# A change to a kernel

A Trainium2 kernel in raw Bass. Each change is traced through the code before it is run; then its result is given, and at the end why.

## The inputs

From the reference program:

~~~python
D_MODEL = 1024
BATCH = 1
SEQ = 512
DEPTH = 2
N_A_LAYERS = DEPTH // 2
N_B_LAYERS = DEPTH - N_A_LAYERS
EPS = 1e-5
N_MOD = 9
D_FF = 2816
FFN_HALF = 0.5
SSM_EXPAND = 2
D_INNER = SSM_EXPAND * D_MODEL
SSM_HEADDIM = 64
SSM_HEADS = D_INNER // SSM_HEADDIM
SSM_GROUPS = 8
SSM_STATE = 128
CONV_WIDTH = 4
CHUNK = 128
CONV_DIM = D_INNER + 2 * SSM_GROUPS * SSM_STATE
IN_PROJ_DIM = D_INNER + CONV_DIM + SSM_HEADS
ATT_HEADS = 16
KV_HEADS = 4
HEAD_DIM = 64
WINDOW = 128
kernel_name = "yoco_mamba2_swa_sink_macaron_adaln"
_drawn_inputs = setup_inputs
def setup_inputs(seed: int = 0) -> dict:
    key = jax.random.key(seed)
    ks = jax.random.split(key, 32)
    f32 = jnp.float32
    nrm = lambda k, shape, s: jax.random.normal(k, shape, f32) * s
    D = D_MODEL
    dt0 = jnp.exp(jax.random.uniform(ks[10], (N_A_LAYERS, SSM_HEADS), f32,
                                     np.log(1e-3), np.log(1e-1)))
    dt_bias = dt0 + jnp.log(-jnp.expm1(-dt0))
    return {
        "x": nrm(ks[0], (BATCH, SEQ, D), 1.0),
        "c": nrm(ks[1], (BATCH, D), 1.0),
        "ffn_norm_w": 1.0 + nrm(ks[2], (DEPTH, 2, D), 0.02),
        "ffn_w_gu": nrm(ks[3], (DEPTH, 2, D, 2 * D_FF), D ** -0.5),
        "ffn_w_down": nrm(ks[4], (DEPTH, 2, D_FF, D), D_FF ** -0.5),
        "mod_w": nrm(ks[5], (DEPTH, D, N_MOD * D), 0.5 * D ** -0.5),
        "mod_b": nrm(ks[6], (DEPTH, N_MOD * D), 0.02),
        "mix_norm_w": 1.0 + nrm(ks[7], (DEPTH, D), 0.02),
        "ssm_w_in": nrm(ks[8], (N_A_LAYERS, D, IN_PROJ_DIM), D ** -0.5),
        "ssm_conv_w": nrm(ks[9], (N_A_LAYERS, CONV_WIDTH, CONV_DIM), CONV_WIDTH ** -0.5),
        "ssm_conv_b": nrm(ks[11], (N_A_LAYERS, CONV_DIM), 0.02),
        "ssm_dt_bias": dt_bias,
        "ssm_a_log": jnp.log(jax.random.uniform(ks[12], (N_A_LAYERS, SSM_HEADS), f32, 1.0, 16.0)),
        "ssm_d": 1.0 + nrm(ks[13], (N_A_LAYERS, SSM_HEADS), 0.1),
        "ssm_norm_w": 1.0 + nrm(ks[14], (N_A_LAYERS, D_INNER), 0.02),
        "ssm_w_out": nrm(ks[15], (N_A_LAYERS, D_INNER, D), D_INNER ** -0.5),
        "kv_norm_w": 1.0 + nrm(ks[16], (D,), 0.02),
        "kv_mod_w": nrm(ks[17], (D, 2 * D), 0.5 * D ** -0.5),
        "kv_mod_b": nrm(ks[18], (2 * D,), 0.02),
        "w_kv": nrm(ks[19], (D, 2 * KV_HEADS * HEAD_DIM), D ** -0.5),
        "b_kv": nrm(ks[20], (2 * KV_HEADS * HEAD_DIM,), 0.02),
        "attn_w_q": nrm(ks[21], (N_B_LAYERS, D, ATT_HEADS * HEAD_DIM), D ** -0.5),
        "attn_b_q": nrm(ks[22], (N_B_LAYERS, ATT_HEADS * HEAD_DIM), 0.02),
        "attn_sinks": nrm(ks[23], (N_B_LAYERS, ATT_HEADS), 0.5),
        "attn_w_o": nrm(ks[24], (N_B_LAYERS, ATT_HEADS * HEAD_DIM, D), (ATT_HEADS * HEAD_DIM) ** -0.5),
        "attn_b_o": nrm(ks[25], (N_B_LAYERS, D), 0.02),
        "final_norm_w": 1.0 + nrm(ks[26], (D,), 0.02),
    }
def setup_inputs(seed=0):
    import zlib
    import numpy as np
    out = dict(_drawn_inputs(seed))
    spreads = {}
    factors = {'ffn_norm_w': 8.0,
     'mix_norm_w': 6.58,
     'ssm_conv_b': 21.217,
     'ssm_d': 200.0,
     'ssm_norm_w': 26.613,
     'kv_norm_w': 21.356,
     'kv_mod_b': 8.0,
     'b_kv': 64.0,
     'attn_b_q': 8.0,
     'attn_sinks': 200.0,
     'attn_b_o': 64.0,
     'final_norm_w': 23.397}
    for name, (base, spread) in spreads.items():
        noise = np.random.default_rng([zlib.crc32(name.encode()), seed]).standard_normal(out[name].shape)
        drawn = base * np.exp(spread * noise) if base else spread * noise
        out[name] = __import__('jax').numpy.asarray(drawn.astype(out[name].dtype))
    for name, factor in factors.items():
        out[name] = (out[name] * factor).astype(out[name].dtype)
    return out
~~~

## The kernel

This version passes the check below. Parts that the changes do not touch are left out, as marked.

~~~python
from contextlib import ExitStack
import concourse.bass as bass
from concourse import mybir
F32 = mybir.dt.float32
F32R = mybir.dt.float32r
ALU = mybir.AluOpType
ACT = mybir.ActivationFunctionType
AX = mybir.AxisListType
P = 128
D = 1024
T = 512
DT = D // P
FF = 2816
FT = FF // P
DIN = 2048
HEADS, GROUPS, HPG, HDIM = 32, 8, 4, 64
NCH = T // P
# ... lines 18 to 20 left out
RING = 4
ONE = 1
SLAB = 8 * P
GU_SLABS = 2 * FT
DOWN_SPJ = 3
FFN_SLABS = GU_SLABS + DOWN_SPJ * DT
IN_SLABS = 6 * GROUPS
OUT_SLABS = 2 * DT
KV_SLABS = 4
Q_SLABS = DT
O_SLABS = DT
S_FFN0 = 0
S_IN = S_FFN0 + FFN_SLABS
S_OUT = S_IN + IN_SLABS
S_FFN1 = S_OUT + OUT_SLABS
S_KV = S_FFN1 + FFN_SLABS
S_FFN2 = S_KV + KV_SLABS
S_Q = S_FFN2 + FFN_SLABS
S_O = S_Q + Q_SLABS
# ... lines 40 to 42 left out
 M_SH1B, M_SC1B, M_G1B, M_SHMB, M_SCMB, M_GMB, M_SH2B, M_SC2B, M_G2B) = range(20)
NMOD = 20
# ... lines 45 to 48 left out
COLS = {}
# ... lines 50 to 53 left out
    COLS[_name] = (_at, _at + _n)
    _at += _n
NCOLS = _at
# ... lines 57 to 61 left out
def trunk(nc, w_stream, w_mod, w_dt, x_in, c_in, cols_in, ssm_cols_in, ssm_rows_in, att_rows_in, out):
    ctx = ExitStack()
    with ctx:
        def sem(name):
            return ctx.enter_context(nc.semaphore(name))
# ... lines 67 to 69 left out
        eps = sb(ctx, "eps", [P, 1])
        spare = sb(ctx, "spare", [P, 17])
        cols = sb(ctx, "cols", [P, NCOLS])
        mod = sb(ctx, "mod", [P, NMOD, DT])
        scale_col = sb(ctx, "scale_col", [P, DT])
# ... lines 75 to 78 left out
        h_hi = sb(ctx, "h_hi", [P, DT, T], F32R)
        h_lo = sb(ctx, "h_lo", [P, DT, T], F32R)
# ... lines 81 to 83 left out
        tmp = sb(ctx, "tmp", [P, 2, T])
        sumsq = sb(ctx, "sumsq", [P, T])
        rstd = sb(ctx, "rstd", [P, T])
# ... lines 87 to 97 left out
        with ExitStack() as s:
            y_hi = sb(s, "y_hi", [P, 16, T], F32R)
            y_lo = sb(s, "y_lo", [P, 16, T], F32R)
# ... lines 101 to 109 left out
                after = sb(r, "after", [P, P])
# ... lines 111 to 130 left out
        with ExitStack() as s:
            k_all = sb(s, "k_all", [P, 2, T])
            v_all = sb(s, "v_all", [P, NCH, KV * HDIM])
            with ExitStack() as r:
                sb(r, "gap", [P, 2 * D])
                hkv_hi = sb(r, "hkv_hi", [P, DT, T], F32R)
                hkv_lo = sb(r, "hkv_lo", [P, DT, T], F32R)
            q_all = sb(s, "q_all", [P, DT, T])
            q_cur = sb(s, "q_cur", [P, 2, T])
            o_hi = sb(s, "o_hi", [P, DT, T], F32R)
            o_lo = sb(s, "o_lo", [P, DT, T], F32R)
# ... lines 142 to 150 left out
        bank = [ctx.enter_context(nc.psum_tensor(f"bank{i}", [P, T], F32)) for i in range(8)]
        raw_loaded = [sem(f"raw_loaded{i}") for i in range(RING)]
        w_hi, w_lo, slab_used = sem("w_hi"), sem("w_lo"), sem("slab_used")
# ... lines 154 to 164 left out
        t_ready, h_hi_ready, h_lo_ready = sem("t_ready"), sem("h_hi_ready"), sem("h_lo_ready")
        silu_done, a_ready, a_hi_ready, a_lo_ready = (
            sem("silu_done"), sem("a_ready"), sem("a_hi_ready"), sem("a_lo_ready"))
        out_ready, out_stored = sem("out_ready"), sem("out_stored")
        block = ctx.enter_context(nc.Block())
        def load_slab(sp, n, slot):
            sp.wait_ge(w_lo, n - RING + 1)
            sp.dma_start(raw[:, slot, :], w_stream[n]).then_inc(raw_loaded[slot], 16)
        def prep_hi(act, b4, l, width=SLAB):
            s = l % RING
            act.wait_ge(raw_loaded[s], 16 * (b4 + l // RING) + 16)
            act.wait_ge(slab_used, 4 * b4 + l + 1)
            nc.scalar.activation(w_hi_sb[:, s, 0:width], raw[:, s, 0:width], ACT.Copy).then_inc(w_hi, 1)
        def prep_lo(dve, b4, l, width=SLAB):
            s = l % RING
            dve.wait_ge(w_hi, 4 * b4 + l + 1)
            nc.vector.tensor_tensor(w_lo_sb[:, s, 0:width], raw[:, s, 0:width], w_hi_sb[:, s, 0:width],
                                    ALU.subtract).then_inc(w_lo, 1)
# ... lines 183 to 186 left out
        def use_slab(pe, b4, l, ps, m_hi, m_lo, k0=0, tiles=8, ktiles=8, ready=None):
            s = l % RING
            pe.wait_ge(w_lo, 4 * b4 + l + 1)
            for k in range(tiles):
                if ready is not None:
                    ready(k0 + k)
                w = slice(k * P, (k + 1) * P)
                mm = product3(ps, w_hi_sb[:, s, w], w_lo_sb[:, s, w], m_hi[:, k0 + k, :], m_lo[:, k0 + k, :],
                              k0 + k == 0, k0 + k == ktiles - 1)
            mm.then_inc(slab_used, 1)
        half = (slice(0, T // 2), slice(T // 2, T))
        h_before = (0, 8, 24, 40, 56, 64, 80)
        def x_before(st):
# ... lines 200 to 207 stand in the diff
                for q in range(2):
                    s = l + q
                    if k == 0:
                        pe.wait_ge(w_lo, 4 * b4 + s + 1)
                    mm = product3(banks[q][:, half[hf]], w_hi_sb[:, s, w], w_lo_sb[:, s, w],
                                  m_hi[:, k, half[hf]], m_lo[:, k, half[hf]], k == 0, k == 7)
                    if k == 7 and hf == 1:
                        mm.then_inc(slab_used, 1)
        def use_pair(pe, b4, l, banks, m_hi, m_lo, ready=None):
            for k in range(8):
# ... lines 218 to 220 left out
                for q in range(2):
                    s = (l + q) % RING
                    if k == 0:
                        pe.wait_ge(w_lo, 4 * b4 + l + q + 1)
                    mm = product3(banks[q][:, :], w_hi_sb[:, s, w], w_lo_sb[:, s, w], m_hi[:, k, :], m_lo[:, k, :],
                                  k == 0, k == 7)
                    if k == 7:
                        mm.then_inc(slab_used, 1)
# ... lines 229 to 237 left out
        def mod_collect(dve, v):
            dve.wait_ge(mod_step, 8 * v + 8)
            b = cols[:, COLS["modb"][0]:COLS["modb"][1]].rearrange("p (v j) -> p v j", j=DT)
            nc.vector.tensor_tensor(mod[:, v, :], mod[:, v, :], b[:, v, :], ALU.add).then_inc(mod_col, 1)
        def load_mod(sp, m, slot, first=False):
            if not first:
                sp.wait_ge(mod_step, m - 1)
            sp.dma_start(mod_raw[:, slot, :], w_mod[m]).then_inc(mod_loaded[slot], 16)
        def square(act, st, j):
            act.wait_ge(x_ready, x_before(st) + j + 1)
            nc.scalar.activation(tmp[:, 0, :], x[:, j, :], ACT.Square).then_inc(sq_ready, 1)
        def square_half(act, st, hf):
            act.wait_ge(x_ready, x_before(st) + 8 + hf)
            nc.scalar.activation(tmp[:, 0, half[hf]], x[:, DT - 1, half[hf]], ACT.Square).then_inc(sq_ready, 1)
        def clear_sum(dve):
            nc.vector.memset(sumsq[:, :], 0.0)
            nc.vector.memset(tmp[:, 0, :], 0.0).then_inc(ss_step, 1)
        def add_square(dve, st, j):
            dve.wait_ge(sq_ready, ONE + x_before(st) + j)
            dve.wait_ge(ss_step, 9 * (st - 1) + j + 1)
            nc.vector.tensor_tensor(sumsq[:, :], sumsq[:, :], tmp[:, 0, :], ALU.add).then_inc(ss_step, 1)
        def stat_tensor(pe, st, hf):
            pe.wait_ge(ss_step, 9 * st)
            if hf == 1:
                pe.wait_ge(rs_step, rs_before(st) + 1)
            nc.tensor.matmul(bank[6][:, half[hf]], ones[:, :], sumsq[:, half[hf]], start=True, stop=False)
            pe.wait_ge(sq_ready, ONE + x_before(st) + 8 + hf)
            nc.tensor.matmul(bank[6][:, half[hf]], ones[:, :], tmp[:, 0, half[hf]], start=False,
                             stop=True).then_inc(stat_done, 1)
# ... lines 267 to 273 stand in the diff
            nc.scalar.activation(rstd[:, at], rstd[:, at], ACT.Exp, scale=-0.5).then_inc(rs_step, 1)
# ... lines 275 to 292 stand in the diff
                if between is not None:
                    between(j)
            rest(DT - 1)
        def norm_scalar(act, hs, sh, hi, hf=None, between=None):
            at = slice(0, T) if hf is None else half[hf]
# ... lines 298 to 327 stand in the diff
            nc.vector.scalar_tensor_tensor(x[:, DT - 1, half[hf]], ps[:, half[hf]], gate, x[:, DT - 1, half[hf]],
                                           ALU.mult, ALU.add).then_inc(x_ready, 1)
        def widths(l, spj):
            return 6 * P if spj == DOWN_SPJ and l % spj == spj - 1 else SLAB
        def last_tile_tensor(pe, n, spj, ps, m_hi, m_lo, ktiles, st, stat_after):
            for hf in range(2):
                for s in range(spj):
                    r = (n + s) % RING
                    if hf == 0:
                        pe.wait_ge(w_lo, n + s + 1)
                    for k in range(8 * s, min(8 * s + 8, ktiles)):
                        w = slice((k - 8 * s) * P, (k - 8 * s + 1) * P)
                        mm = product3(ps[hf][:, half[hf]], w_hi_sb[:, r, w], w_lo_sb[:, r, w],
                                      m_hi[:, k, half[hf]], m_lo[:, k, half[hf]], k == 0, k == ktiles - 1)
                        if hf == 1 and k == stat_after:
                            stat_tensor(pe, st, 0)
                    if hf == 1:
                        mm.then_inc(slab_used, 1)
                if hf == 0:
                    mm.then_inc(half_done, 1)
        def project_tensor(pe, n0, ktiles, spj, m_hi, m_lo, ready, st, stat_after):
            for j in range(DT - 1):
                if spj == 1 and j > 1:
                    pe.wait_ge(x_ready, x_before(st) + j - 1)
                for s in range(spj):
                    use_slab(pe, n0 // 4, j * spj + s, bank[4 + j % 2][:, :], m_hi, m_lo, 8 * s,
                             min(8, ktiles - 8 * s), ktiles, ready if j == 0 else None)
# ... lines 355 to 392 stand in the diff
                        mod_block(dve, v, k)
                    if j % 2 == 1:
                        mod_collect(dve, v)
                add_square(dve, st, j)
                if j < DT - 1:
                    dve.wait_ge(slab_used, RING + n0 + (j + 1) * spj)
                    nc.vector.scalar_tensor_tensor(x[:, j, :], bank[4 + j % 2][:, :], gate(j), x[:, j, :],
                                                   ALU.mult, ALU.add).then_inc(x_ready, 1)
# ... lines 401 to 408 stand in the diff
            turns = FT // 2
            if mod0 is None:
                if halved:
                    turn(0, None, 0, True)
# ... lines 413 to 422 left out
        def down_mod(mod0):
            return None if mod0 is None else mod0 + MOD_GU
        def ffn_tensor(pe, k, n0, hs, st, mod0=None, halved=False):
            def turn(i, v, part, first=False):
                b4 = n0 // 4 + i
                ready = lambda j: pe.wait_ge(h_lo_ready, h_before[hs] + j + 1)
# ... lines 429 to 444 stand in the diff
                def preps(u):
                    prep_hi(act, b4, 2 * u + 2)
                    prep_hi(act, b4, 2 * u + 3)
                def leave(u):
                    f = 2 * i + u
                    act.wait_ge(slab_used, RING + 4 * b4 + 2 * u + 1)
                    act.wait_ge(a_ready, ONE + FT * k + f)
                    nc.scalar.activation(tmp[:, 0, :], bank[2 * u][:, :], ACT.Silu).then_inc(silu_done, 1)
                    act.wait_ge(a_ready, ONE + FT * k + f + 1)
                    nc.scalar.activation(a_hi[:, f, :], tmp[:, 1, :],
                                         ACT.Copy).then_inc(a_hi_ready, 1)
                if first:
                    preps(1)
                    leave(0)
                    leave(1)
                else:
                    preps(0)
# ... lines 462 to 467 stand in the diff
            def turn(i, v, part, first=False):
                b4 = n0 // 4 + i
                def blocks(u):
                    if v is not None:
                        for q in range(2):
                            mod_block(dve, v, 4 * part + 2 * u + q)
                def preps(u, with_blocks):
                    for q in range(2):
                        if with_blocks and v is not None:
                            mod_block(dve, v, 4 * part + 2 * u + q)
                        prep_lo(dve, b4, 2 * u + 2 + q)
                def leave(u):
                    f = 2 * i + u
                    dve.wait_ge(silu_done, FT * k + f + 1)
                    dve.wait_ge(slab_used, RING + 4 * b4 + 2 * u + 2)
                    dve.wait_ge(a_lo_ready, ONE + FT * k + f)
                    nc.vector.tensor_tensor(tmp[:, 1, :], tmp[:, 0, :], bank[2 * u + 1][:, :],
                                            ALU.mult).then_inc(a_ready, 1)
                    dve.wait_ge(a_hi_ready, FT * k + f + 1)
                    nc.vector.tensor_tensor(a_lo[:, f, :], tmp[:, 1, :], a_hi[:, f, :],
                                            ALU.subtract).then_inc(a_lo_ready, 1)
                if first:
# ... lines 490 to 497 stand in the diff
                    preps(1, True)
                    leave(1)
                if part == 1:
# ... lines 501 to 503 left out
            nc.vector.tensor_scalar(gate_col[:, :], mod[:, g, :], 0.5, None, ALU.mult).then_inc(col_step, 1)
            dve.wait_ge(col_step, cols_before + 1)
            project_vector(dve, n0 + GU_SLABS, DOWN_SPJ, lambda j: gate_col[:, j:j + 1], st, last, down_mod(mod0))
# ... lines 507 to 521 left out
        def scan_a_tensor(pe, g, pp, c):
# ... lines 523 to 529 left out
            for n, (tri, ready) in enumerate(((after_r, seg_ready), (ones_r, sum_ready))):
# ... lines 531 to 533 left out
                mm.then_inc(ready, 1)
# ... lines 535 to 547 left out
            mm.then_inc(y_done, 1)
            if c < NCH - 1:
                nc.tensor.matmul(bank[7][:, 0:HPG * HDIM], b_tok[:, :], x_dec[:, :, :].rearrange("p h d -> p (h d)"),
                                 start=True, stop=True).then_inc(st_done, 1)
# ... lines 552 to 559 stand in the diff
            for k in range(DT):
                mm = product3(bank[4][0:HEADS, :], wdt_hi[:, k, :], wdt_lo[:, k, :], h_hi[:, k, :], h_lo[:, k, :],
                              k == 0, k == DT - 1)
            mm.then_inc(dtp_done, 1)
            pe.wait_ge(soft_act, 1)
            pe.wait_ge(ssm_consts, 6)
            for c in range(NCH):
                mm = nc.tensor.transpose(bank[5][:, c * HEADS:(c + 1) * HEADS], rstd[0:HEADS, chunk[c]],
# ... lines 568 to 573 left out
            def group(i, pp, last=False):
                g = 2 * i + pp
                b4 = n4 + 1 + 3 * i
# ... lines 577 to 587 left out
                for c in range(NCH):
                    if c and not last:
                        slab(c + 1)
                    if c in (1, 2) and last:
                        pe.wait_ge(z_read, 2 * g + c)
                        pe.wait_ge(y_lo_ready, ONE + 8)
# ... lines 594 to 608 left out
            for j in range(2):
                use_slab(pe, S_OUT // 4, 2 + j, bank[j][:, :], y_hi, y_lo, 8, 8, 16,
                         lambda f: pe.wait_ge(y_lo_ready, ONE + f + 1))
            for j in range(2, DT - 1):
                pe.wait_ge(x_ready, x_before(2) + j - 1)
# ... lines 614 to 620 stand in the diff
            return v[:, g, t, tap:tap + 1]
        def conv_tile(pp, t):
            return xs[:, pp, t, :] if t < 2 else bc[:, pp, t - 2, :]
        def conv_scalar(act, g, pp, t, used, ps):
            act.wait_ge(slab_used, used)
            nc.scalar.activation(conv_tile(pp, t), ps, ACT.Identity, bias=conv_cols(g, t, 4),
# ... lines 627 to 639 left out
        def ssm_scalar(act):
            n4 = S_IN // 4
# ... lines 642 to 648 left out
            nc.scalar.activation(rstd[0:HEADS, :], bank[4][0:HEADS, :], ACT.Copy).then_inc(soft_act, 1)
# ... lines 650 to 661 left out
            def group(i, pp, last=False):
                g = 2 * i + pp
                b4 = n4 + 1 + 3 * i
                used = RING + 4 * b4 + 6 * pp
                def z_copy(t):
                    act.wait_ge(slab_used, used + t + 1)
                    if t == 0:
                        act.wait_ge(gstat_done, ONE + g)
# ... lines 670 to 694 left out
                for t in range(2):
                    act.wait_ge(gate_step, 4 * g + 2 * t + 2)
                    nc.scalar.activation(zs[:, t, :], tmp[:, t, :], ACT.Square).then_inc(gsq_ready, 1)
# ... lines 698 to 700 left out
                act.wait_ge(gstat_done, ONE + g + 1)
# ... lines 702 to 704 left out
                nc.scalar.activation(rstd[:, :], rstd[:, :], ACT.Exp, scale=-0.5).then_inc(grs_step, 1)
                for t in range(2):
                    act.wait_ge(yn_ready, 2 * g + t + 1)
                    nc.scalar.activation(y_hi[:, 2 * g + t, :], tmp[:, t, :], ACT.Copy).then_inc(y_hi_ready, 1)
# ... lines 709 to 723 left out
        def ssm_vector(dve):
            n4 = S_IN // 4
# ... lines 726 to 739 left out
            bias = ssm_rows[:, 0:HEADS].unsqueeze(1).broadcast_to([P, NCH, HEADS])
# ... lines 741 to 776 left out
            def group(i, pp, last=False):
                g = 2 * i + pp
                b4 = n4 + 1 + 3 * i
# ... lines 780 to 831 left out
                dve.wait_ge(y_lo_ready, ONE + 2 * g)
                for t in range(2):
# ... lines 834 to 837 left out
                    nc.vector.tensor_tensor(tmp[:, t, :], tmp[:, t, :], zs[:, t, :], ALU.mult).then_inc(gate_step, 1)
# ... lines 839 to 842 left out
                for t in range(2):
                    dve.wait_ge(gate_step, 4 * g + 2 * t + 2)
                    nc.vector.scalar_tensor_tensor(tmp[:, t, :], tmp[:, t, :],
                                                   ssm_cols[:, bass.ds(2 * g + (SSM_CONV + 16 + t), 1)],
                                                   rstd[:, :], ALU.mult, ALU.mult).then_inc(yn_ready, 1)
# ... lines 848 to 857 left out
            dve.wait_ge(y_lo_ready, ONE + 16)
            clear_sum(dve)
            for j in range(DT):
# ... lines 861 to 866 left out
                if j < DT - 1:
                    dve.wait_ge(slab_used, RING + S_OUT + (3 + j if j < 2 else 2 * j + 2))
                    nc.vector.scalar_tensor_tensor(x[:, j, :], bank[j % 2][:, :], mod[:, M_GMA, j:j + 1], x[:, j, :],
                                                   ALU.mult, ALU.add).then_inc(x_ready, 1)
                else:
                    dve.wait_ge(half_done, 2)
                    update_half(dve, bank[1], mod[:, M_GMA, j:j + 1], 0)
        k_ready, v_ready = sem("k_ready"), sem("v_ready")
        def kv_tensor(pe):
# ... lines 876 to 884 stand in the diff
                    for k in range(DT):
                        w = slice(k * P, (k + 1) * P)
                        mm = product3(bank[2 + hf][:, o], hkv_hi[:, k, chunk[c]], hkv_lo[:, k, chunk[c]],
                                      w_hi_sb[:, 2:4, w], w_lo_sb[:, 2:4, w], k == 0, k == DT - 1)
# ... lines 889 to 908 stand in the diff
                                        att_rows[:, 0:KV * HDIM].unsqueeze(1).broadcast_to([P, 2, KV * HDIM]),
                                        ALU.add).then_inc(v_ready, 1)
        att_consts, bq_ready, q_ready, gb_step = sem("att_consts"), sem("bq_ready"), sem("q_ready"), sem("gb_step")
# ... lines 912 to 914 left out
        pt_ready, o_done, o_hi_ready, o_lo_ready = (
            sem("pt_ready"), sem("o_done"), sem("o_hi_ready"), sem("o_lo_ready"))
        def att_tensor(pe):
# ... lines 918 to 926 stand in the diff
            pe.wait_ge(att_consts, 6)
            def scores(kt, n):
                tt, half = n // 2, n % 2
# ... lines 930 to 932 left out
                if half == 0:
                    pe.wait_ge(q_cur_ready, 4 * kt + tt + 1)
                pe.wait_ge(masked, ONE + 2 * (u - 1 if n > 1 else 8 * kt))
# ... lines 936 to 942 left out
            def turn(kt, n):
                half = n % 2
# ... lines 945 to 953 left out
            def values(kt, n):
                tt, half = n // 2, n % 2
# ... lines 956 to 959 left out
                if half == 0:
                    pe.wait_ge(o_lo_ready, ONE + 4 * kt + max(tt - 1, 0))
# ... lines 962 to 968 left out
            with pe.Fori(0, 2) as kt:
                for n in range(3):
                    scores(kt, n)
                for n in range(8):
                    turn(kt, n)
# ... lines 974 to 980 stand in the diff
                if u < 3:
                    prep_hi(act, S_Q // 4, 2 * u + 4)
                    prep_hi(act, S_Q // 4, 2 * u + 5)
                for t in range(2 * u, 2 * u + 2):
                    act.wait_ge(slab_used, RING + S_Q + t + 1)
                    nc.scalar.activation(q_all[:, t, :], bank[t % 4][:, :], ACT.Identity,
                                         bias=bq8[:, t:t + 1], scale=HDIM ** -0.5).then_inc(q_ready, 1)
            act.wait_ge(q_ready, ONE + 8)
            def copy_q(kt, tt):
                if tt >= 2:
                    act.wait_ge(scored, ONE + 2 * (8 * kt + 2 * tt - 2))
                else:
                    act.wait_ge(scored, ONE + 16 * kt)
# ... lines 994 to 1002 left out
            def turned(kt, n):
                lo = P if n % 2 == 0 else 0
                for ab in range(2):
                    act.wait_ge(probs_turned, 2 * (8 * kt + n) + ab + 1)
                    nc.scalar.activation(probs_t[:, ab, :, :].rearrange("p n q -> p (n q)")[:, lo:],
                                         bank[4 + ab][:, lo:], ACT.Copy).then_inc(pt_ready, 1)
            def output_hi(kt, tt):
                act.wait_ge(o_done, ONE + 8 * kt + 2 * tt + 2)
                nc.scalar.activation(o_hi[:, 4 * kt + tt, :], bank[6 + tt % 2][:, :], ACT.Copy).then_inc(o_hi_ready, 1)
# ... lines 1012 to 1026 left out
        def att_vector(dve):
            b = COLS["b_q"][0]
            nc.vector.tensor_scalar(bq8[:, :], cols[:, b:b + DT], HDIM ** -0.5, None, ALU.mult).then_inc(bq_ready, 1)
            nc.vector.tensor_tensor(gb_o[:, :], mod[:, M_GMB, :], col("b_o"), ALU.mult).then_inc(gb_step, 1)
# ... lines 1031 to 1036 left out
            dve.wait_ge(k_ready, 2)
            dve.wait_ge(v_ready, 2)
            def pads(kt):
                for ab in range(2):
                    half = slice(ab * HDIM, (ab + 1) * HDIM)
                    nc.vector.tensor_copy(k_pad[half, ab, P:], k_all[half, kt, :]).then_inc(pad_ready, 1)
                dve.wait_ge(o_done, ONE + 8 * kt)
                v = v_all[:, :, :].rearrange("p c (k d) -> p c k d", k=2)
                for ab in range(2):
                    half = slice(ab * HDIM, (ab + 1) * HDIM)
                    op = nc.vector.tensor_copy(v_pad[:, :, ab, half], v[:, :, kt, half])
                op.then_inc(pad_ready, 1)
            def mask_and_max(kt, n):
                tt, half = n // 2, n % 2
# ... lines 1051 to 1054 left out
                for ab in range(2):
                    dve.wait_ge(scored, ONE + 2 * u + ab + 1)
                    nc.vector.tensor_tensor(probs[:, n % 3, 2 * ab:2 * ab + 2, :],
                                            bank[2 * half + ab][:, :].rearrange("p (b k) -> p b k", b=2),
                                            mask[:, half, :, :], ALU.add).then_inc(masked, 1)
                dve.wait_ge(masked, ONE + 2 * u + 2)
# ... lines 1061 to 1082 left out
            def output_lo(kt, tt):
                dve.wait_ge(o_hi_ready, 4 * kt + tt + 1)
                nc.vector.tensor_tensor(o_lo[:, 4 * kt + tt, :], bank[6 + tt % 2][:, :], o_hi[:, 4 * kt + tt, :],
                                        ALU.subtract).then_inc(o_lo_ready, 1)
# ... lines 1087 to 1104 left out
        def _(sp):
            sp.dma_start(c_row[:, :], c_in.partition_broadcast(P)).then_inc(c_loaded, 16)
            for m in range(8 * MOD_FIRST):
                sp.dma_start(first_mod[:, m, :], w_mod[m]).then_inc(first_loaded[m], 16)
                if m == 1:
                    sp.dma_start(cols[:, :], cols_in).then_inc(in_loaded, 16)
                    sp.dma_start(x[:, :, :].rearrange("p j t -> p (j t)"), x_in).then_inc(x_loaded, 16)
                if m == 10:
                    for n in range(2):
                        sp.dma_start(raw[:, n, :], w_stream[n]).then_inc(raw_loaded[n], 16)
            for n in range(2, RING):
                sp.dma_start(raw[:, n, :], w_stream[n]).then_inc(raw_loaded[n], 16)
            for m in range(2):
                load_mod(sp, 8 * MOD_FIRST + m, m, first=True)
            for n in (4, 5):
                load_slab(sp, n, n % RING)
            def slabs_and_mods(n0, m0):
# ... lines 1122 to 1130 stand in the diff
                def down_turn(i, last):
                    for jj in range(4):
                        for q in range(3 if jj % 2 else 5):
                            k = 8 * (jj // 2) + 5 * (jj % 2) + q
                            if not last or k < 14:
                                load_mod(sp, 16 * i + (m0 + 8 * MOD_GU + k), k % 2)
                            if q < DOWN_SPJ:
                                l = n0 + GU_SLABS + DOWN_SPJ * jj + q
# ... lines 1139 to 1149 left out
            sp.wait_ge(slab_used, RING + S_IN)
            sp.dma_start(ssm_cols[:, :], ssm_cols_in).then_inc(ssm_loaded, 16)
            sp.dma_start(wdt[:, :, :].rearrange("p k h -> p (k h)"), w_dt).then_inc(ssm_loaded, 16)
            sp.dma_start(ssm_rows[:, :], ssm_rows_in.partition_broadcast(P)).then_inc(ssm_loaded, 16)
            slabs(S_IN + 6, S_FFN1 + 6)
            sp.wait_ge(slab_used, RING + S_FFN1)
# ... lines 1156 to 1158 left out
            sp.wait_ge(mod_step, 8 * NMOD)
            sp.dma_start(att_rows[:, :], att_rows_in.partition_broadcast(P)).then_inc(att_loaded, 16)
            slabs(S_KV + 6, SLABS)
            for j in range(4, DT + 1, 4):
                sp.wait_ge(out_ready, j)
                sp.dma_start(out[:, j - 4:j, half[0]], x[:, j - 4:j, half[0]]).then_inc(out_stored, 16)
            for j in range(2, DT + 1, 2):
                sp.wait_ge(out_ready, DT + j)
                sp.dma_start(out[:, j - 2:j, half[1]], x[:, j - 2:j, half[1]]).then_inc(out_stored, 16)
            sp.wait_ge(out_stored, 16 * 6)
        @block.gpsimd
        def _(pool):
            nc.gpsimd.memset(ones[:, :], 1.0).then_inc(slab_used, RING)
            nc.gpsimd.memset(eps[:, :], EPS).then_inc(consts, 1)
            for n, starts_at_one in enumerate((sq_ready, a_ready, a_lo_ready, y_lo_ready, gstat_done, q_ready, scored, masked,
                                               o_done, o_lo_ready)):
                nc.gpsimd.memset(spare[:, n:n + 1], 0.0).then_inc(starts_at_one, 1)
            pool.wait_ge(slab_used, RING + S_IN)
            pool.wait_ge(a_lo_ready, ONE + FT)
# ... lines 1178 to 1186 left out
            pool.wait_ge(slab_used, RING + S_Q)
# ... lines 1188 to 1203 left out
        def _(act):
# ... lines 1205 to 1209 left out
            act.wait_ge(consts, 1)
            rstd_scalar(act, 0)
            prep_hi(act, 0, 0)
            prep_hi(act, 0, 1)
# ... lines 1214 to 1227 stand in the diff
            rstd_scalar(act, 6, 0)
            square_half(act, 6, 1)
            rstd_scalar(act, 6, 1)
        @block.vector
        def _(dve):
            dve.wait_ge(c_ready, 1)
            for v in range(MOD_FIRST):
# ... lines 1235 to 1238 left out
                else:
                    prep_lo(dve, 0, 0)
                    prep_lo(dve, 0, 1)
                mod_collect(dve, v)
            dve.wait_ge(mod_col, 2)
            columns_vector(dve, 1, M_SC1A, col("nw_ffn0"))
            norm_vector(dve, 0, 0, M_SH1A, h_hi, h_lo)
# ... lines 1246 to 1262 stand in the diff
            ffn_vector(dve, 3, S_FFN3, M_G2B, 6, None, 10, halved=True, last=True)
            w = COLS["nw_final"][0]
            for hf in range(2):
                dve.wait_ge(rs_step, rs_before(6) + 2 * hf + 2)
                for j in range(DT):
                    nc.vector.scalar_tensor_tensor(x[:, j, half[hf]], x[:, j, half[hf]], cols[:, w + j:w + j + 1],
                                                   rstd[:, half[hf]], ALU.mult, ALU.mult).then_inc(out_ready, 1)
                    if hf == 0 and j == 3:
                        dve.wait_ge(slab_used, RING + SLABS)
                        update_half(dve, bank[7], gate, 1)
        @block.tensor
        def _(pe):
            pe.wait_ge(slab_used, RING)
# ... lines 1276 to 1287 left out
def lay_out(i):
# ... lines 1289 to 1323 left out
    cols = np.concatenate([columns(v) for v in (
# ... lines 1325 to 1349 left out
~~~

## The check

Each version is built for the chip and then run in the instruction-level simulator with its race detector on. The run must end, and the outputs must be finite and agree with the reference within bounds. A version can fail by a data race, a semaphore race, a deadlock, NaN or inf, wrong values, a read of memory that it has not written, or a refusal by the build. The simulator fills memory that was never written with NaN and refuses most reads of bytes that still belong to an earlier tile.

## Change 1, to the kernel above

~~~diff
--- before.py
+++ after.py
@@ -200,8 +200,10 @@
             return 9 * (st - 1)
         def rs_before(st):
             return 4 * st - 2 if st else 0
-        def use_pair_half(pe, b4, l, banks, m_hi, m_lo, hf, ready=None):
+        def use_pair_half(pe, b4, l, banks, m_hi, m_lo, hf, ready=None, stat=None):
             for k in range(8):
+                if k == 6 and stat is not None:
+                    stat_tensor(pe, stat, 1)
                 if ready is not None:
                     ready(8 * hf + k)
                 w = slice(k * P, (k + 1) * P)
@@ -267,7 +269,6 @@
         def rstd_scalar(act, st, hf=None):
             at = slice(0, T) if hf is None else half[hf]
             done = 2 * (hf or 0) + rs_before(st)
-            nc.scalar.activation(spare[:, 10 + st:11 + st], eps[:, 0:1], ACT.Ln)
             act.wait_ge(stat_done, done // 2 + 1)
             nc.scalar.activation(rstd[:, at], bank[6][:, at], ACT.Ln, bias=eps[:, 0:1], scale=1.0 / D).then_inc(rs_step, 1)
             act.wait_ge(rs_step, done + 1)
@@ -275,18 +276,23 @@
         def columns_vector(dve, count, sc, w):
             nc.vector.scalar_tensor_tensor(scale_col[:, :], mod[:, sc, :], 1.0, w, ALU.add, ALU.mult).then_inc(col_step, 1)
             dve.wait_ge(col_step, count)
+        def norm_tile(j, hf):
+            if hf is None:
+                return tmp[:, j % 2, :]
+            return (tmp[:, 0, half[0]], tmp[:, 1, half[0]], tmp[:, 1, half[1]])[j % 3]
         def norm_vector(dve, st, hs, sh, hi, lo, hf=None, between=None):
             at = slice(0, T) if hf is None else half[hf]
             h0 = h_before[hs] + 8 * (hf or 0)
+            depth = 2 if hf is None else 3
             def rest(j):
                 dve.wait_ge(h_hi_ready, h0 + j + 1)
-                nc.vector.scalar_tensor_tensor(lo[:, j, at], tmp[:, j % 2, at], mod[:, sh, j:j + 1], hi[:, j, at],
+                nc.vector.scalar_tensor_tensor(lo[:, j, at], norm_tile(j, hf), mod[:, sh, j:j + 1], hi[:, j, at],
                                                ALU.add, ALU.subtract).then_inc(h_lo_ready, 1)
             dve.wait_ge(rs_step, rs_before(st) + (4 if hf == 1 or hf is None and st else 2))
             for j in range(DT):
-                if h0 + j > 1:
-                    dve.wait_ge(h_lo_ready, h0 + j - 1)
-                nc.vector.scalar_tensor_tensor(tmp[:, j % 2, at], x[:, j, at], scale_col[:, j:j + 1], rstd[:, at],
+                if h0 + j >= depth:
+                    dve.wait_ge(h_lo_ready, h0 + max(j - depth + 1, 0))
+                nc.vector.scalar_tensor_tensor(norm_tile(j, hf), x[:, j, at], scale_col[:, j:j + 1], rstd[:, at],
                                                ALU.mult, ALU.mult).then_inc(t_ready, 1)
                 if j:
                     rest(j - 1)
@@ -298,30 +304,31 @@
             h0 = h_before[hs] + 8 * (hf or 0)
             for j in range(DT):
                 act.wait_ge(t_ready, h0 + j + 1)
-                nc.scalar.activation(hi[:, j, at], tmp[:, j % 2, at], ACT.Identity, bias=mod[:, sh, j:j + 1],
+                nc.scalar.activation(hi[:, j, at], norm_tile(j, hf), ACT.Identity, bias=mod[:, sh, j:j + 1],
                                      ).then_inc(h_hi_ready, 1)
                 if between is not None:
                     between(j)
-        def turn_over_scalar(act, st, hs, sh, hi, n1):
+        def turn_over_scalar(act, st, hs, sh, hi, n1, late=False):
             def between(j):
-                if j == 1:
-                    prep_hi(act, n1 // 4, 2)
+                if j == 0 and late:
+                    prep_hi(act, n1 // 4, 1)
                 if j == 4:
                     square_half(act, st, 1)
-                if j == 6:
-                    prep_hi(act, n1 // 4, 3)
+                if j in (5, 6):
+                    prep_hi(act, n1 // 4, j - 3)
             rstd_scalar(act, st, 0)
             norm_scalar(act, hs, sh, hi, 0, between)
             rstd_scalar(act, st, 1)
             norm_scalar(act, hs, sh, hi, 1)
-        def turn_over_vector(dve, st, hs, sh, hi, lo, n1, gate):
+        def turn_over_vector(dve, st, hs, sh, hi, lo, n1, gate, late=False):
             def between(j):
-                if j == 2:
-                    prep_lo(dve, n1 // 4, 2)
+                if j == 2 and late:
+                    prep_lo(dve, n1 // 4, 1)
                 if j == 4:
                     dve.wait_ge(slab_used, RING + n1)
                     update_half(dve, bank[7], gate, 1)
             norm_vector(dve, st, hs, sh, hi, lo, 0, between)
+            prep_lo(dve, n1 // 4, 2)
             prep_lo(dve, n1 // 4, 3)
             norm_vector(dve, st, hs, sh, hi, lo, 1)
         def update_half(dve, ps, gate, hf):
@@ -355,38 +362,35 @@
             if spj == 1:
                 pe.wait_ge(x_ready, x_before(st) + DT - 2)
             last_tile_tensor(pe, n0 + spj * (DT - 1), spj, (bank[5], bank[7]), m_hi, m_lo, ktiles, st, stat_after)
+        def log_exp_tables():
+            nc.scalar.preload_act_table_set("natural_log_exp_and_others")
+        def silu_tables():
+            nc.scalar.preload_act_table_set("silu_and_others")
         def project_scalar(act, n0, spj, st, last=False):
+            log_exp_tables()
             for j in range(DT):
-                late = []
                 for s in range(spj):
                     l = j * spj + s + 2
                     if last and l >= DT * spj:
                         continue
-                    if j == DT - 1 and l >= spj * j + RING:
-                        late.append(l)
-                    else:
+                    if j < DT - 1 or l < spj * j + RING:
                         prep_hi(act, n0 // 4, l, widths(l, spj))
                 if j < DT - 1:
                     square(act, st, j)
                 else:
                     square_half(act, st, 0)
-                for l in late:
-                    prep_hi(act, n0 // 4, l, SLAB)
         def project_vector(dve, n0, spj, gate, st, last=False, mod0=None):
             clear_sum(dve)
             for j in range(DT):
                 v = None if mod0 is None else mod0 + j // 2
                 at = 5 * (j % 2)
-                late = []
                 for s in range(spj):
                     if v is not None:
                         mod_block(dve, v, at + s)
                     l = j * spj + s + 2
                     if last and l >= DT * spj:
                         continue
-                    if j == DT - 1 and l >= spj * j + RING:
-                        late.append(l)
-                    else:
+                    if j < DT - 1 or l < spj * j + RING:
                         prep_lo(dve, n0 // 4, l, widths(l, spj))
                 if v is not None:
                     for k in range(at + spj, 8 if j % 2 else 5):
@@ -401,8 +405,6 @@
                 else:
                     dve.wait_ge(half_done, st)
                     update_half(dve, bank[5], gate(j), 0)
-                for l in late:
-                    prep_lo(dve, n0 // 4, l, SLAB)
             if mod0 is not None:
                 dve.wait_ge(mod_col, mod0 + MOD_DOWN)
         def ffn_turns(eng, mod0, turn, halved):
@@ -429,16 +431,15 @@
                 if first:
                     for hf in range(2):
                         for u in range(2):
-                            use_pair_half(pe, b4, 2 * u, bank[2 * u:2 * u + 2], h_hi, h_lo, hf, ready if u == 0 else None)
-                            if hf == 0 and u == 0:
-                                stat_tensor(pe, st - 1, 1)
+                            use_pair_half(pe, b4, 2 * u, bank[2 * u:2 * u + 2], h_hi, h_lo, hf,
+                                          ready if u == 0 else None, st - 1 if hf == u == 0 else None)
                     pe.wait_ge(a_ready, ONE + FT * k + 1)
                     return
                 for u in range(2):
                     use_pair(pe, b4, 2 * u, bank[2 * u:2 * u + 2], h_hi, h_lo, ready if u == 0 and not halved else None)
             ffn_turns(pe, mod0, turn, halved)
             project_tensor(pe, n0 + GU_SLABS, FT, DOWN_SPJ, a_hi, a_lo,
-                           lambda f: pe.wait_ge(a_lo_ready, ONE + FT * k + f + 1), st, 7)
+                           lambda f: pe.wait_ge(a_lo_ready, ONE + FT * k + f + 1), st, 3)
         def ffn_scalar(act, k, n0, st, mod0=None, halved=False, last=False):
             def turn(i, v, part, first=False):
                 b4 = n0 // 4 + i
@@ -462,6 +463,7 @@
                     leave(0)
                     preps(1)
                     leave(1)
+            silu_tables()
             ffn_turns(act, mod0, turn, halved)
             project_scalar(act, n0 + GU_SLABS, DOWN_SPJ, st, last)
         def ffn_vector(dve, k, n0, g, st, mod0, cols_before, halved=False, last=False):
@@ -490,8 +492,8 @@
                     preps(1, False)
                     leave(0)
                     blocks(0)
+                    leave(1)
                     blocks(1)
-                    leave(1)
                 else:
                     preps(0, True)
                     leave(0)
@@ -552,8 +554,7 @@
         def ssm_tensor(pe):
             n4 = S_IN // 4
             ready = lambda j: pe.wait_ge(h_lo_ready, h_before[1] + j + 1)
-            use_pair_half(pe, n4, 0, bank[0:2], h_hi, h_lo, 0, ready)
-            stat_tensor(pe, 1, 1)
+            use_pair_half(pe, n4, 0, bank[0:2], h_hi, h_lo, 0, ready, 1)
             use_pair_half(pe, n4, 2, bank[2:4], h_hi, h_lo, 0)
             use_pair_half(pe, n4, 0, bank[0:2], h_hi, h_lo, 1, ready)
             pe.wait_ge(wdt_split, 2)
@@ -614,7 +615,7 @@
                 for part in range(2):
                     use_slab(pe, S_OUT // 4, 2 * j + part, bank[j % 2][:, :], y_hi, y_lo, 8 * part, 8, 16)
             pe.wait_ge(x_ready, x_before(2) + DT - 2)
-            last_tile_tensor(pe, S_OUT + 2 * (DT - 1), 2, (bank[1], bank[7]), y_hi, y_lo, 16, 2, 7)
+            last_tile_tensor(pe, S_OUT + 2 * (DT - 1), 2, (bank[1], bank[7]), y_hi, y_lo, 16, 2, 3)
         SOFT_A = 17
         def conv_cols(g, t, tap):
             v = ssm_cols[:, 0:SSM_CONV].rearrange("p (g t k) -> p g t k", g=GROUPS, t=4)
@@ -876,9 +877,8 @@
             n4 = S_KV // 4
             ready = lambda j: pe.wait_ge(h_lo_ready, h_before[3] + j + 1)
             for hf in range(2):
-                use_pair_half(pe, n4, 0, bank[0:2], hkv_hi, hkv_lo, hf, ready)
+                use_pair_half(pe, n4, 0, bank[0:2], hkv_hi, hkv_lo, hf, ready, 3 if hf == 0 else None)
                 if hf == 0:
-                    stat_tensor(pe, 3, 1)
                     pe.wait_ge(w_lo, 4 * n4 + 4)
                 for c in range(2 * hf, 2 * hf + 2):
                     o = slice((c - 2 * hf) * 2 * P, (c - 2 * hf + 1) * 2 * P)
@@ -889,20 +889,16 @@
             mm.then_inc(slab_used, 2)
         def kv_scalar(act):
             n4 = S_KV // 4
-            norm_scalar(act, 4, M_SH1B, h_hi)
+            norm_scalar(act, 4, M_SH1B, h_hi, None, lambda j: prep_hi(act, n4, j) if j in (4, 5) else None)
             for l in range(2):
                 act.wait_ge(slab_used, RING + S_KV + l + 1)
                 b = COLS["b_k"][0] + l
                 nc.scalar.activation(k_all[:, l, :], bank[l][:, :], ACT.Identity, bias=cols[:, b:b + 1]).then_inc(k_ready, 1)
-            prep_hi(act, n4, 4)
-            prep_hi(act, n4, 5)
         def kv_vector(dve):
             n4 = S_KV // 4
             columns_vector(dve, 7, M_SC1B, col("nw_ffn2"))
-            norm_vector(dve, 3, 4, M_SH1B, h_hi, h_lo)
+            norm_vector(dve, 3, 4, M_SH1B, h_hi, h_lo, None, lambda j: prep_lo(dve, n4, j) if j in (4, 5) else None)
             dve.wait_ge(att_loaded, 16)
-            for l in range(2, 4):
-                prep_lo(dve, n4, l + 2)
             dve.wait_ge(slab_used, RING + S_KV + 4)
             for l in range(2):
                 nc.vector.tensor_tensor(v_all[:, 2 * l:2 * l + 2, :], bank[2 + l][:, :].rearrange("p (c d) -> p c d", c=2),
@@ -918,9 +914,8 @@
             ready = lambda j: pe.wait_ge(h_lo_ready, h_before[5] + j + 1)
             for hf in range(2):
                 for u in range(2):
-                    use_pair_half(pe, S_Q // 4, 2 * u, bank[2 * u:2 * u + 2], h_hi, h_lo, hf, ready if u == 0 else None)
-                    if hf == 0 and u == 0:
-                        stat_tensor(pe, 4, 1)
+                    use_pair_half(pe, S_Q // 4, 2 * u, bank[2 * u:2 * u + 2], h_hi, h_lo, hf,
+                                  ready if u == 0 else None, 4 if hf == u == 0 else None)
             for u in range(2):
                 pe.wait_ge(q_ready, ONE + 2 * u + 2)
                 use_pair(pe, S_Q // 4 + 1, 2 * u, bank[2 * u:2 * u + 2], h_hi, h_lo)
@@ -974,7 +969,7 @@
                     if n + 3 < 8:
                         scores(kt, n + 3)
                     values(kt, n)
-            project_tensor(pe, S_O, 8, 1, o_hi, o_lo, lambda f: pe.wait_ge(o_lo_ready, ONE + f + 1), 5, 4)
+            project_tensor(pe, S_O, 8, 1, o_hi, o_lo, lambda f: pe.wait_ge(o_lo_ready, ONE + f + 1), 5, 3)
         def att_scalar(act):
             act.wait_ge(bq_ready, 1)
             for u in range(4):
@@ -1122,9 +1117,9 @@
                 def gu_turn(i, blocks):
                     for u in range(2):
                         for q in range(2):
+                            load_slab(sp, 4 * i + (n0 + 2 * u + q), (n0 + 2 * u + q) % RING)
                             if blocks:
                                 load_mod(sp, 4 * i + (m0 + 2 * u + q), q)
-                            load_slab(sp, 4 * i + (n0 + 2 * u + q), (n0 + 2 * u + q) % RING)
                 with sp.Fori(0, 2 * MOD_GU) as i:
                     gu_turn(i, True)
                 gu_turn(2 * MOD_GU, False)
@@ -1214,14 +1209,14 @@
             act.wait_ge(mod_col, 2)
             norm_scalar(act, 0, M_SH1A, h_hi)
             ffn_scalar(act, 0, S_FFN0, 1, mods0)
-            turn_over_scalar(act, 1, 1, M_SHMA, h_hi, S_IN)
+            turn_over_scalar(act, 1, 1, M_SHMA, h_hi, S_IN, late=True)
             ssm_scalar(act)
             turn_over_scalar(act, 2, 2, M_SH2A, h_hi, S_FFN1)
             ffn_scalar(act, 1, S_FFN1, 3, mods1, halved=True)
-            turn_over_scalar(act, 3, 3, M_KVSH, hkv_hi, S_KV)
+            turn_over_scalar(act, 3, 3, M_KVSH, hkv_hi, S_KV, late=True)
             kv_scalar(act)
             ffn_scalar(act, 2, S_FFN2, 4)
-            turn_over_scalar(act, 4, 5, M_SHMB, h_hi, S_Q)
+            turn_over_scalar(act, 4, 5, M_SHMB, h_hi, S_Q, late=True)
             att_scalar(act)
             turn_over_scalar(act, 5, 6, M_SH2B, h_hi, S_FFN3)
             ffn_scalar(act, 3, S_FFN3, 6, halved=True, last=True)
@@ -1246,17 +1241,17 @@
             ffn_vector(dve, 0, S_FFN0, M_G1A, 1, mods0, 1)
             columns_vector(dve, 3, M_SCMA, col("nw_mix0"))
             gate = gate_col[:, DT - 1:DT]
-            turn_over_vector(dve, 1, 1, M_SHMA, h_hi, h_lo, S_IN, gate)
+            turn_over_vector(dve, 1, 1, M_SHMA, h_hi, h_lo, S_IN, gate, late=True)
             ssm_vector(dve)
             columns_vector(dve, 4, M_SC2A, col("nw_ffn1"))
             turn_over_vector(dve, 2, 2, M_SH2A, h_hi, h_lo, S_FFN1, mod[:, M_GMA, DT - 1:DT])
             ffn_vector(dve, 1, S_FFN1, M_G2A, 3, mods1, 4, halved=True)
             columns_vector(dve, 6, M_KVSC, col("nw_kv"))
-            turn_over_vector(dve, 3, 3, M_KVSH, hkv_hi, hkv_lo, S_KV, gate)
+            turn_over_vector(dve, 3, 3, M_KVSH, hkv_hi, hkv_lo, S_KV, gate, late=True)
             kv_vector(dve)
             ffn_vector(dve, 2, S_FFN2, M_G1B, 4, None, 7)
             columns_vector(dve, 9, M_SCMB, col("nw_mix1"))
-            turn_over_vector(dve, 4, 5, M_SHMB, h_hi, h_lo, S_Q, gate)
+            turn_over_vector(dve, 4, 5, M_SHMB, h_hi, h_lo, S_Q, gate, late=True)
             att_vector(dve)
             columns_vector(dve, 10, M_SC2B, col("nw_ffn3"))
             turn_over_vector(dve, 5, 6, M_SH2B, h_hi, h_lo, S_FFN3, mod[:, M_GMB, DT - 1:DT])
~~~

### Trace

1. Hunks in order.
- a. `use_pair_half` gains `stat`; `stat_tensor(pe, stat, 1)` is issued at k==6 (bank[6], rs_step, sq_ready).
- b. `rstd_scalar` loses the dummy Ln into `spare`.
- c. `norm_tile`: the halved norm rotates three pieces of `tmp`; new h_lo_ready wait.
- d. `turn_over_*`: preps of slabs n1+1 (late) and n1+2 move; the late preps leave `project_*`.
- e. `preload_act_table_set` calls.
- f. `stat_after` 7 or 4 becomes 3.
- g. First FFN turn on the vector engine: `leave(1)` before `blocks(1)`.
- h. KV: preps of slabs 4, 5 move into the norm.
- i. SP: `load_slab` before `load_mod`.

2. Hunk a, deadlock? For st=1, PE at k=6 has passed `ready(5)`, h_lo_ready≥8+6, then needs `rs_step ≥ rs_before(1)+1 = 3` and `sq_ready ≥ 1+0+8+1 = 10`. The latter comes from `square_half(act,1,1)` at ACT j=4. That needs x_ready≥9 from `update_half` at DVE j=4, which needs `slab_used ≥ RING+n1`. That count comes from `last_tile_tensor`, earlier on PE. None of these depends on k=6, 7. The matmuls write bank[6], while the open groups sit in banks 0, 1. The Ln read of half 0 in bank[6] is covered by the rs_step wait. No cycle.

3. Hunk c, aliasing. Half 0 used `tmp[:, j%2, half0]` and now adds `tmp[:,1,half1]` at j=2, 5. `square_half(…,1)` writes `tmp[:,0,half1]`, which is not in the rotation. Last earlier user of `tmp[:,1,:]` after an FFN: the a_lo subtract reads it and raises a_lo_ready. PE waits on that before the down matmuls, and DVE waits on slab_used and half_done after them. After SSM, `dve.wait_ge(y_lo_ready, ONE + 16)` covers it. After attention no printed line uses `tmp[:,1]`; some attention lines are left out.

4. Hunk c, counts. hs=1, hf=0, h0=8, depth 3: j=0,1,2 wait h_lo≥8; j=3 waits 9, j=7 waits 13. Tile j reuses the piece of tile j-3. `rest(j-3)` raises h_lo to h0+j-2, equal to h0+(j-3+1). That `rest` itself waited for h_hi, so ACT's read is done too. For hf=1, h0=16: j=0..2 wait 16, all of half 0 finished. For hf=None, depth 2, hs=4, h0=56: j=0,1 wait 56 (earlier 55, 56), raised by DVE's own earlier `rest(7)`; j=7 waits 62 as before. With hs=0, j≥2 waits j-1, unchanged.

5. A new alias in half 1: j=0 now writes `tmp[:,0,half0]`, no longer `tmp[:,0,half1]`. Readers of the former: `rest(6)` of half 0 (covered by h_lo≥16) and `stat_tensor(st,0)` (covered through the rs_step wait). In half 0, j=0 writes the same piece as before, behind `rs_step ≥ rs_before+2`, which follows stat_done. Closed.

6. Hunk d, order of preps. With spj=3, j=7: l=23, 24, 25; the test `l < 21+4` keeps 23, 24 and drops 25 = 24+1, slab n1+1. `late=True` stands at the three turn-overs after FFN 0, 1, 2 (S_IN, S_KV, S_Q); FFN 3 is `last`. With spj=1 (S_O): l=9 < 11, nothing late, and S_FFN3 has no late flag. The SSM-out code is untouched. ACT's order is n1+1 (j=0), n1+2 (j=5), n1+3 (j=6); DVE's is n1+1 (j=2), then n1+2, n1+3. FFN_SLABS = 44+24 = 68 and S_KV = 68+48+16+68 = 200, all multiples of 4, so `4*b4+l` equals the slab index. The w_hi and w_lo counts stay monotone in slab order.

7. Hunk d, deadlock? `prep_hi(n1+1)` waits slab_used ≥ n1+2, that is slab n1-3 used. In `last_tile_tensor` that is s=0 in hf=1, incremented after k=7. PE passes `stat_tensor(st,0)` at k=3, which needs `square_half(st,0)`, issued before on ACT. It then reaches k=7 with no further wait. ACT blocks after norm j=0; DVE's `rest(0)` at j=1 has its h_hi, `rest(1)` at j=2 needs ACT j=1, which resumes once the prep passes. The load of raw n1+1 waits w_lo ≥ n1-2, long past. `prep_hi(n1+2)`, `(n1+3)` need n1+3 and n1+4, the remaining increments of the last tile. PE's first pair waits w_lo for n1+1, given at DVE j=2. SP order: slab n1+3 needs w_lo ≥ n1, prepared in project. All of these are met.

8. Hunk f. At hf=1, k=3, `stat_tensor(st,0)` waits ss_step ≥ 9·st and sq_ready ≥ ONE+x_before+8. The chain is half_done (raised at the end of hf=0), then `update_half(…,0)`, then `square_half`. Do ACT or DVE block earlier on a later PE increment? For spj=3 at j=7, prep l=24 needs n0+25 = RING+n0+21, tile 6 finished. For spj=1, l=9 needs n0+10, slab 5 used. For SSM out the prep lines are left out; the old k=7 call came after the matmul that carries the first hf=1 increment, so k=3 puts its waits ahead of that increment. The old spj=1 value 4 was already before it.

9. Hunk h. `prep_hi(act,n4,4)` waits slab_used ≥ S_KV+5, slab KV0 used, raised in `use_pair_half` hf=1 at k=7. That needs h_lo ≤ 40+16 = 56 from hs=3, complete before `kv_vector`. l=5 needs S_KV+6, from the same loop. Slots 0, 1 are overwritten; the V matmuls read `w_hi_sb[:, 2:4]`. Raw parity: `16*(b4 + l//4)+16`, unchanged. SP issues slabs S_KV+4, +5 before `slabs(S_KV + 6, …)`; those lines are left out, but `load_slab` needs only w_lo ≥ S_KV+1, +2. DVE j=4: `rest(3)` runs, then `prep_lo(4)` needs ACT past j=4, which needs t_ready of j=4, already issued. j=5 is the same. `att_loaded` still precedes the v_all add.

10. Hunks g, i. `leave(1)` waits on silu_done, slab_used, a_lo_ready and a_hi_ready; ACT's leave(1) needs a_ready from leave(0), not mod blocks. `mod_block` is left out. On SP, slab n needs w_lo ≥ n-3 and now precedes mod m. The FFN loop starts six slabs in (n=4, 5 loaded before). DVE interleaves `mod_block` then `prep_lo`. A cycle needs prep_lo(n-4) to follow mod_block(m). The old order put mod m+1 after slab n and slab n+1 after mod m+1; the new one shifts by one. DVE prep_lo of index 4i+2+q follows block 4i+q; SP slab 6+4i+q needs prep_lo 2+4i+q, hence block 4i+q, while its paired mod is 4i+q+2, since two were loaded first. Block 4i+q was loaded two steps earlier. The calling offsets are left out; on these numbers no cycle forms.

11. Hunks b, e. The dummy Ln carried no wait or increment, and `spare[:,10+st]` has no printed reader. `consts` is awaited before the first use of eps. The calls that follow the preloads are `prep_hi` calls with their own waits. The Trainium skill, "ScalarE: Activation LUTs", names `natural_log_exp_and_others` and says a back-end pass puts a load before any activation that needs one. On `silu_and_others` and on this builder call the Trainium skill does not say; no printed line shows a refusal.

12. Weighing. No fault was found on the printed lines. The riskiest new access is the write of `tmp[:,1,half1]` in the three-deep rotation, closed by `dve.wait_ge(h_lo_ready, h0 + max(j - depth + 1, 0))`. The remaining risks are a build refusal of the preload call and an ordering in the lines left out. The forecast is a pass.

Verdict before the run: it passes the check (chance of passing: 66 in 100).

### Result

The version failed with a data race.

~~~text
PsumBankConflict: PSUM bank conflict (core 0): Activation READ(bank0) and the earlier PE WRITE(bank0) both use PSUM bank 0, partitions 0-31, and nothing orders them: the earlier instruction is PE instruction #5846 and engine Activation is only synchronized with PE instructions through #5789.
Prior Instruction I-10403 :  PE Matmult out=[dt.float32@bank0_set:[[512, 128], [1, 512]]] in=[dt.float32r@h_hi_set+512:[[4096, 128], [1, 512]], dt.float32r@w_lo_sb_set+128:[[4096, 128], [1, 128]]] start_tensor_calc=False stop_tensor_calc=False tile_size=(128, 128) tile_position=(0, 0) 
Current Instruction I-1993 : ACT Activation wait:S[slab_used]>=205 out=[dt.float32@k_all_set:[[1024, 128], [1, 512]]] in=[dt.float32@bank0_set:[[512, 128], [1, 512]], dt.float32@cols_set+240:[[242, 128], [1, 1]], 1, 0] func=ActivationFunctionType.Identity  update:S[k_ready]++1
~~~

## Trying a fix

The Activation read of bank 0 into `k_all` waits `slab_used>=205`, that is RING+S_KV+0+1 = 4+200+1. The PE write uses tile k=1 at full width, `h_hi_set+512` against `w_lo_sb_set+128`, so it is slab 204 in slot 0: the first `use_pair` of FFN 2. Its gates are `w_lo` 205 and `h_lo_ready`. Before the change `prep_hi(act, n4, 4)` followed both K copies, so `w_lo` 205 also proved them done. Hunk h moved that prep into the norm, before the copies, and the proof went. Bank 1 loses it likewise. PE needs `k_ready` 2 before FFN 2; this keeps the early preps. Banks 2 and 3 stay covered, as `w_lo` 207 comes after the V adds on the vector engine.

~~~diff
--- before.py
+++ after.py
@@ -888,4 +888,5 @@
                                       w_hi_sb[:, 2:4, w], w_lo_sb[:, 2:4, w], k == 0, k == DT - 1)
             mm.then_inc(slab_used, 2)
+            pe.wait_ge(k_ready, 2)
         def kv_scalar(act):
             n4 = S_KV // 4
~~~

`k_ready` gets exactly two increments, one after each K copy, so the wait orders the FFN 2 writes of banks 0 and 1 after both reads. No cycle forms: the copies need `slab_used` 205 and 206, raised earlier on PE, and the norm with its two preps needs nothing from FFN 2. What remains is a fault hidden behind this one, in the Q turn-over, attention or FFN 3, which the failed run had perhaps not reached. Chance of passing: 85 in 100.

The patched version passed the check.

The message names bank 0 only, and the passing run bears out that its K copy needed an order against the later PE writes; that bank 1 needed it too follows from the code, since both copies had been covered by the same prep. The patch cures that fault, though on a chip it was not run. It gives up an overlap: FFN 2's matmuls can no longer start during the last tiles of the norm, even though the two early preps stay. The pass covers the change as a whole; no run tested another hunk alone. No other printed place needs the same wait.

## Why change 1 failed

Two engines that use one PSUM bank × quadrant need a semaphore order, reads against writes included. The rule comes from the Trainium skill, "PSUM — Partial Sum Buffer", and the check's message applies it.

Before the change the copies were protected by the chain copies → w_hi → w_lo → PE: `prep_hi(act, n4, 4)` stood behind both copies on the ScalarE queue. The wait of each copy on `slab_used` shows only that its K tile is finished; it does not hold back later PE writes.

A chip could be harmed too, depending on timing: either a `PSUM_COLLISION` with wrong reads, or FFN partial sums copied as K.

The trace in hindsight. Step 9 went wrong. It checked that the moved preps' waits can be met and which weight slots they overwrite: "Slots 0, 1 are overwritten; the V matmuls read `w_hi_sb[:, 2:4]`". It treated a prep as a guard of weight slots alone and never asked what its increment releases.

The question was open to reading. Slabs `n4`, l=4, 5 are FFN 2's first pair, and `use_pair` waits for them and then writes `bank[2*u:2*u+2]`. The diff shows the two `prep_hi` lines leaving their place after the reads of `bank[l]`. In the failing version `k_ready` is awaited in the printed code only by `att_vector`, so nothing printed took over the order. Step 1h also listed no banks for that hunk.

Step 12's "No fault was found" and its choice of the `tmp` rotation as riskiest followed from this gap. The patched version keeps that rotation and the preload calls, and it passed.

To carry over. When a weight prep is moved earlier on its engine, list the instructions it jumps over and the PE matmuls that its increment releases. If a skipped instruction reads or writes a PSUM bank that those matmuls write, in the same quadrant, check that another wait still orders the two.
